# A change to a kernel

A Trainium2 kernel in Tile. Each change is traced through the code before it is run; then its result is given, and at the end why.

## The inputs

From the reference program:

~~~python
D_MODEL = 1024
BATCH = 1
SEQ = 1024
DEPTH = 1
DEC_BATCH = 8
DEC_SEQ = 1
PAST_LEN = 8192
PAGE_SIZE = 128
MIX_WIDTH = 2 * D_MODEL
CONV_CH = MIX_WIDTH // 2
CONV_GROUPS = 16
SHORT_CONV_W = 3
SSM_CH = MIX_WIDTH - CONV_CH
SSM_HEAD_DIM = 64
SSM_HEADS = SSM_CH // SSM_HEAD_DIM
SSM_GROUPS = 2
SSM_STATE = 128
SSM_CONV_W = 4
SSM_CHUNK = 128
XBC_CH = SSM_CH + 2 * SSM_GROUPS * SSM_STATE
IN_COLS = 3 * CONV_CH + SSM_CH + XBC_CH + SSM_HEADS
D_FF = 4 * D_MODEL
ALPHA = (2 * DEPTH) ** 0.25
BETA = (8 * DEPTH) ** -0.25
LN_EPS = 1e-5
RMS_EPS = 1e-5
kernel_name = 'hymba_style_shortconv_mamba2_deepnorm_adaln_step'
_first_inputs = setup_inputs
_narrow_inputs = setup_inputs
~~~

The reference program's inputs, by name, type and shape:

~~~text
x_prompt: float32 [1, 1024, 1024]
x_sample: float32 [8, 1, 1024]
state_conv: float32 [1, 8, 2, 1024]
state_ssm_conv: float32 [1, 8, 3, 1536]
state_ssm: float32 [1, 8, 16, 64, 128]
c_prompt: float32 [1, 1024]
c_sample: float32 [8, 1024]
w_ada: float32 [1, 1024, 6144]
b_ada: float32 [1, 6144]
w_in: float32 [1, 1024, 5648]
conv_w: float32 [1, 3, 1024]
conv_norm_w: float32 [1, 1024]
ssm_conv_w: float32 [1, 4, 1536]
ssm_conv_b: float32 [1, 1536]
dt_bias: float32 [1, 16]
a_log: float32 [1, 16]
d_skip: float32 [1, 16]
ssm_norm_w: float32 [1, 1024]
w_out: float32 [1, 2048, 1024]
ln1_g: float32 [1, 1024]
ln1_b: float32 [1, 1024]
w_up: float32 [1, 1024, 4096]
w_down: float32 [1, 4096, 1024]
ln2_g: float32 [1, 1024]
ln2_b: float32 [1, 1024]
~~~

## The kernel

This version passes the check below. Lines that stand in the diff are not repeated here, as marked.

~~~python
from contextlib import ExitStack
import numpy as np
import concourse.bacc as bacc
import concourse.bass as bass
import concourse.tile as tile
from concourse import mybir
from concourse.bass_utils import run_bass_kernel_spmd
F32 = mybir.dt.float32
F32R = mybir.dt.float32r
AF = mybir.ActivationFunctionType
ALU = mybir.AluOpType
PSUM = bass.MemoryType.PSUM
DRAM = bass.MemoryType.DRAM
P = 128
D = 1024
TP = 1024
NS = 8
T = TP + NS
NB = 3
BW = T // NB
KD = D // P
HEADS = 16
HD = 64
NST = 128
DFF = 4096
EPS = 1e-5
ALPHA = 2.0 ** 0.25
V_CONVW = 0
V_CNORM = V_CONVW + 24
V_SCW = V_CNORM + 8
V_SCB = V_SCW + 48
V_DSK = V_SCB + 12
V_SNORM = V_DSK + 8
V_G1 = V_SNORM + 8
V_B1 = V_G1 + 8
V_G2 = V_B1 + 8
V_B2 = V_G2 + 8
# ... lines 38 to 44 stand in the diff
def blk(ap, lo, hi):
    return ap[:, lo * BW:hi * BW].rearrange("p (b n) -> p b n", n=BW)
def build(tc, ctx, a):
    nc = tc.nc
    dma = nc.sync.dma_start
    act = nc.scalar.activation
    ts = nc.vector.tensor_scalar
    tt = nc.vector.tensor_tensor
    stt = nc.vector.scalar_tensor_tensor
    mm = nc.tensor.matmul
# ... lines 55 to 61 stand in the diff
        uid[0] += 1
        return f"{s}_{uid[0]}"
    def slab(tag, dt=F32):
        return sp.tile([P, T], dt, tag=tag, name=nm(tag), bufs=SLOTS.get(tag, 1))
    def tmp(w=T):
# ... lines 67 to 94 stand in the diff
        stt(y, w, 1.5, y, op0=ALU.add, op1=ALU.mult)
    def vc(base, j):
        return vec[:, base + j:base + j + 1]
    def wsplit(src, w=1024, tags=None):
        def part(tag, dt):
            if tags is None:
                return sp.tile([P, w], dt, tag=tag, name=nm(tag), bufs=2)
            tag = tags["raw whi wlo".split().index(tag)]
            return sp.tile([P, w], dt, tag=tag, name=nm(tag), bufs=SLOTS.get(tag, 1))
        raw = part("raw", F32)
        dma(raw, src)
        hi = part("whi", F32R)
        nc.scalar.copy(hi, raw)
        lo = part("wlo", F32R)
        tt(lo, raw, hi, op=ALU.subtract)
        return hi, lo
    order = [("win", m) for m in [40, 41, 42, 43] + list(range(32, 40))]
    for j in range(8):
        order += [("win", 8 + j), ("win", 16 + j), ("win", j)]
    order += [("win", 24 + j) for j in range(8)]
    order += [("wout", 0, m) for m in range(8)]
    resident = {}
    for b in range(NB):
        for m in range(8):
            if b and m % 2 == 0:
                continue
            order.append(("wout", 1, m) + ((("raw", f"S{m}", f"S{m + 1}"),) if m % 2 == 0 else ()))
    for f in range(NFA):
        order += [("wup", 4 * f + i) for i in range(4)] + [("wda", f, mp) for mp in range(4)]
    spare = [f"U{i}" for i in range(8, 14)] + ["C0", "C1", "C2", "C3", "G", "G"]
    for f in range(NFB):
        order += [("wup", 4 * NFA + 6 * f + i) for i in range(6)]
        for m in range(8):
            tags = ("raw", spare[2 * m - 4], spare[2 * m - 3])
            order.append(("wdb", f, m) + ((tags,) if f == NFB - 1 and m > 1 else ()))
    ahead = []
    def prefetch():
        if order:
            name, *ix = order.pop(0)
            tags = ix.pop() if isinstance(ix[-1], tuple) else None
            src = a[name]
            for i in ix:
                src = src[i]
            ahead.append(((name, *ix), wsplit(src, 768 if name == "wdb" else 1024, tags)))
    def weights(*key):
        if not ahead:
            prefetch()
        got, w = ahead.pop(0)
        assert got == key, (got, key)
        prefetch()
        return w
    def split(src, thi, tlo):
        nc.scalar.copy(thi, src)
        tt(tlo, src, thi, op=ALU.subtract)
    def cols(ap, b):
        return ap[:, b * BW:(b + 1) * BW]
    def term(ps, w, x, i, n, b):
        ko, xh, xl = x
        w_h, w_l = (t[:, ko * P:(ko + 1) * P] for t in w)
        for q, (wt, xt) in enumerate(((w_h, xh), (w_h, xl), (w_l, xh))):
            mm(ps[:, :BW], wt, cols(xt, b), start=(i == 0 and q == 0), stop=(i == n - 1 and q == 2))
    def product(w, ks, evac, blocks=range(NB)):
        for b in blocks:
            ps = psm()
# ... lines 159 to 225 stand in the diff
    sct = const("sct", (P, 8 * NS * 2))
# ... lines 227 to 240 stand in the diff
        nc.gpsimd.memset(t[:, 0:taps - 1], 0.0)
        body = t[:, taps - 1:taps - 1 + T]
        tail = t[:, taps - 1 + T:w].rearrange("p (b k) -> p b k", k=taps)
        return t, w, body, tail
    def convolve(t, w, taps, tail, state, wt, out_p, out_s):
        nc.gpsimd.tensor_copy(tail[:, :, 0:taps - 1], state)
# ... lines 247 to 253 stand in the diff
        nc.gpsimd.tensor_copy(out_s, tail[:, :, 1:taps])
        first = taps - 1 + T
        nc.gpsimd.tensor_copy(r[:, TP:T], r[:, first:first + NS * taps].rearrange("p (b k) -> p b k", k=taps)[:, :, 0]
                              if first + NS * taps <= n else
                              r[:, first:first + (NS - 1) * taps + 1:taps])
        return r
    sst4 = sst.rearrange("p (i b k) -> p i b k", i=12, k=3)
    sct4 = sct.rearrange("p (i b k) -> p i b k", i=8, k=2)
    def xbc(i, dst):
        t, w, body, tail = padded(4)
# ... lines 264 to 288 stand in the diff
    for b in range(NB):
        pd = psm()
        for k in range(KD):
            for q, x in enumerate((uh[k], ul[k])):
                mm(pd[:32, :BW], wds[:, k, :], cols(x, b), start=(k == 0 and q == 0), stop=(k == KD - 1 and q == 1))
# ... lines 294 to 381 stand in the diff
    def hview(ap):
        return ap.rearrange("p (h d) -> p h d", d=HD)
    def ssd_pre(c):
        sl = slice(c * P, (c + 1) * P)
        xg = [sp.tile([P, 2, 512], F32, tag="xg", name=nm("xg"), bufs=2) for _ in range(2)]
        pc = pss()
        for g in range(2):
            mm(pc[:, g * P:(g + 1) * P], bc[g][:, sl], bc[2 + g][:, sl], start=True, stop=True)
        cbm = sp.tile([P, 2, P], F32, tag="cbm", name=nm("cbm"))
        tt(cbm, pc[:, :2 * P].rearrange("p (g s) -> p g s", s=P), tri.unsqueeze(1).to_broadcast([P, 2, P]), op=ALU.mult)
        pb = pss()
        for g in range(2):
            nc.tensor.transpose(pb[:, g * P:(g + 1) * P], bc[g][:, sl], ident)
        bt = sp.tile([P, 2 * P], F32, tag="bt", name=nm("bt"))
        nc.scalar.copy(bt, pb[:, :2 * P])
        Gs = []
        for g in range(2):
            G = sp.tile([P, 8, P], F32, tag="G", name=nm("G"), bufs=2)
            for q in range(2):
# ... lines 401 to 410 stand in the diff
                    mm(o, lowr, dl.rearrange("p h s -> p (h s)"), start=False, stop=True)
                act(G[:, 4 * q:4 * q + 4, :].rearrange("p h s -> p (h s)"), pg, AF.Exp)
            tt(G, G, cbm[:, g].unsqueeze(1).to_broadcast([P, 8, P]), op=ALU.mult)
            px = pss()
            for i in range(4):
                nc.tensor.transpose(px[:, i * P:(i + 1) * P], xs[4 * g + i][:, sl], ident)
            tt(hview(xg[g][:, 0]), hview(px), heads(dt0, c, g), op=ALU.mult)
            tt(hview(xg[g][:, 1]), hview(px), heads(e2, c, g), op=ALU.mult)
            Gs.append(G)
        return xg, bt, Gs
    def ssd_main(c, pre):
        sl = slice(c * P, (c + 1) * P)
        xg, bt, Gs = pre
        yt = sp.tile([P, D], F32, tag="yt", name=nm("yt"))
        for g in range(2):
            gs = slice(g * 512, (g + 1) * 512)
            if c:
                po = pss()
                mm(po, bc[2 + g][:, sl], st[:, gs], start=True, stop=True)
                tt(hview(yt[:, gs]), hview(po), heads(e1, c, g), op=ALU.mult)
            py = pss()
            for h in range(8):
                mm(py[:, h * HD:(h + 1) * HD], Gs[g][:, h, :], xg[g][:, 0, h * HD:(h + 1) * HD], start=True, stop=True)
            if c:
                tt(yt[:, gs], yt[:, gs], py, op=ALU.add)
            else:
                nc.scalar.copy(yt[:, gs], py)
            pst = pss()
            mm(pst, bt[:, g * P:(g + 1) * P], xg[g][:, 1], start=True, stop=True)
            if c:
                tt(hview(st[:, gs]), hview(st[:, gs]), heads(e3, c, g), op=ALU.mult)
# ... lines 442 to 447 stand in the diff
                nc.tensor.transpose(pt[:, i * P:(i + 1) * P], yt[:, g * 512 + i * P:g * 512 + (i + 1) * P], ident)
            for i in range(4):
                x = xs[4 * g + i][:, sl]
                stt(x, x, vc(V_DSK, 4 * g + i), pt[:, i * P:(i + 1) * P], op0=ALU.mult, op1=ALU.add)
    ycd = [dp.tile([P, T], F32, tag=f"ycd{j}", name=f"ycd{j}") for j in range(8)]
    def stat(dst, w, src, n, b0=0, b1=NB):
        for b in range(b0, b1):
            c = slice(b * BW, (b + 1) * BW)
            pn = pss()
            mm(pn[:, :BW], w, src[:, c], start=True, stop=True)
            act(dst[:, c], pn[:, :BW], AF.Identity, bias=eps, scale=1.0 / n)
    def gated(j):
        gc = tmp()
# ... lines 461 to 467 stand in the diff
    def gated_norm(j, y):
        sq = tmp()
# ... lines 470 to 492 stand in the diff
        return [slab(t, F32R) for t in tags]
    kc = []
    def conv_operand(k):
        y = tmp()
        dma(y, ycd[k])
        h, l = pair(early[k] if k < 4 else (f"U{2 * k}", f"U{2 * k + 1}"))
        split(y, h, l)
        kc.append((k, h, l))
    for g in range(2):
        for j in range(4 * g, 4 * g + 4):
            sz = tmp()
            project(24 + j, lambda b, ps: act(cols(sz, b), ps, AF.Silu))
            if 2 <= j < 6:
                conv_operand(j - 2)
            tt(xs[j], xs[j], sz, op=ALU.mult)
            if j % 4 == 0:
                acc = slab("yc")
                act(acc, xs[j], AF.Square)
            else:
                act(sz, xs[j], AF.Square)
                nc.gpsimd.tensor_tensor(acc, acc, sz, op=ALU.add)
        if g:
            for k in range(4, 8):
# ... lines 516 to 526 stand in the diff
        stt(dst[:, lo:hi], ps[:, :hi - lo], mod[:, row + m, 0:1], dst[:, lo:hi], op0=ALU.mult, op1=ALU.add)
        if b == NB - 1:
            gs = sp.tile([P, NS], F32, tag="gs", name=nm("gs"))
            tt(gs, ps[:, hi - lo:], mod[:, row + m, 1:9], op=ALU.mult)
            tt(dst[:, TP:T], dst[:, TP:T], gs, op=ALU.add)
    for m in range(8):
        dma(x1[m], a["xT"][m])
        act(x1[m], x1[m], AF.Copy, scale=ALPHA)
        product(weights("wout", 0, m), kc, lambda b, ps: gate_add(x1[m], ps, M_G1, m, b))
    ks = []
    for k in range(8):
        h, l = pair(("yc", "yc") if k == 0 else early[k - 1] if k < 5 else (f"U{2 * k - 2}", f"U{2 * k - 1}"))
        split(xs[k], h, l)
        ks.append((k, h, l))
    class Norm:
        def __init__(self, x, tags):
            self.x = x
            self.base, self.s, self.q = [slab(t) for t in tags]
        def add(self, m, b0, b1):
# ... lines 546 to 573 stand in the diff
            rsqrt(self.q[:, c], w[:, c], tmp()[:, c])
        def apply(self, m, b0, b1):
            c = slice(b0 * BW, b1 * BW)
            x = self.x[m]
            tt(x[:, c], x[:, c], self.base[:, c], op=ALU.subtract)
            tt(x[:, c], x[:, c], self.q[:, c], op=ALU.mult)
    va = mod[:, M_SC2:M_SC2 + 8, :]
    vb = mod[:, M_SH2:M_SH2 + 8, :]
    vw = tmp(72).rearrange("p (k c) -> p k c", c=9)
    g1b = vec[:, V_G1:V_G1 + 8].unsqueeze(2).to_broadcast([P, 8, 9])
    b1b = vec[:, V_B1:V_B1 + 8].unsqueeze(2).to_broadcast([P, 8, 9])
    tt(vw, va, b1b, op=ALU.mult)
    tt(vb, vb, vw, op=ALU.add)
    tt(va, va, g1b, op=ALU.mult)
    agb = cp.tile([P, 16], F32, tag="agb", name="agb")
    ts(agb, vec[:, V_G1:V_G1 + 16], ALPHA, None, op0=ALU.mult)
    ln1 = Norm(x1, ("st", "U14", "U15"))
    vh = [h for _, h, _ in ks]
    vl = [l for _, _, l in ks]
    def normed(k, b):
        c = slice(b * BW, (b + 1) * BW)
        cpr = slice(b * BW, min((b + 1) * BW, TP))
        ln1.apply(k, b, b + 1)
        v = tmp()
        act(v[:, cpr], x1[k][:, cpr], AF.Identity, scale=va[:, k, 0:1], bias=vb[:, k, 0:1])
        if b == NB - 1:
# ... lines 600 to 605 stand in the diff
        for m in range(8):
            if b == 0 or m % 2:
                wo[m] = weights("wout", 1, m)
            product(wo[m], ks, lambda b, ps: gate_add(x1[m], ps, M_G1, m, b), (b,))
# ... lines 610 to 618 stand in the diff
    def hidden_start(i):
        nonlocal hn
        h, l = pair(ht[hn % len(ht)])
        hn += 1
        r = tmp()
        def evac(b, ps):
            x = cols(r, b)
            act(x, ps, AF.Relu)
            tt(x, x, x, op=ALU.mult)
            split(x, cols(h, b), cols(l, b))
        return weights("wup", i), evac, (h, l)
    def hidden(i):
        w, evac, hl = hidden_start(i)
        product(w, kv, evac)
        return hl
    for f in range(NFA):
        kh = []
        if f == 0:
            two = [hidden_start(i) for i in range(2)]
            for b in range(NB):
                for w, evac, _ in two:
                    product(w, kv, evac, (b,))
            kh = [t[2] for t in two]
        kh += [hidden(4 * f + i) for i in range(len(kh), 4)]
        for mp in range(4):
            w = weights("wda", f, mp)
            for m in (2 * mp, 2 * mp + 1):
                product(w, [(4 * (m % 2) + i, h, l) for i, (h, l) in enumerate(kh)],
                        lambda b, ps: gate_add(x1[m], ps, M_G2, m, b))
    for f in range(NFB):
        kh = [hidden(4 * NFA + 6 * f + i) for i in range(6)]
        kf = [(i, h, l) for i, (h, l) in enumerate(kh)]
        if f < NFB - 1:
            for m in range(8):
                product(weights("wdb", f, m), kf, lambda b, ps: gate_add(x1[m], ps, M_G2, m, b))
            continue
        ln2 = Norm(x1, ("xg", "xg", "yc"))
# ... lines 656 to 662 stand in the diff
            for m in range(8):
                if b == 0:
                    wd.append(weights("wdb", f, m))
                product(wd[m], kf, lambda b, ps: gate_add(x1[m], ps, M_G2, m, b), (b,))
                ln2.add(m, b, b + 1)
                if b:
                    output(m, b - 1)
            ln2.finish(b, b + 1)
        for m in range(8):
            output(m, NB - 1)
_OUT = {
    "o_y": (8, P, T),
    "o_ncp": (P, 8, 2),
    "o_ncs": (P, 8, NS, 2),
    "o_nsp": (P, 12, 3),
    "o_nss": (P, 12, NS, 3),
    "o_st": (P, D),
    "o_ssm": (8, P, NS, NST),
}
def kernel(**inputs):
    g = {k: np.asarray(v) for k, v in inputs.items()}
    c_ = np.ascontiguousarray
    f32 = np.float32
    def cols(v):
        return v.reshape(-1, P).T
    a = {}
    a["xT"] = c_(np.concatenate([g["x_prompt"][0], g["x_sample"][:, 0]], 0).T).reshape(KD, P, T)
    cc = np.concatenate([g["c_prompt"], g["c_sample"]], 0)
    a["cT"] = c_(cc.reshape(9, KD, P).transpose(2, 1, 0)).reshape(P, 72)
    wa = g["w_ada"][0]
    order = []
    for q in range(4):
        order.append(np.concatenate([wa[:, 256 * q:256 * q + 256], wa[:, D + 256 * q:D + 256 * q + 256]], 1))
    for n in range(4, 12):
        order.append(wa[:, 512 * n:512 * n + 512])
    wa = np.stack(order)
    a["wada"] = c_(wa.reshape(12, 4, 2, P, 512).transpose(0, 1, 3, 2, 4)).reshape(12, 4, P, 1024)
    wi = g["w_in"][0]
    a["win"] = c_(wi[:, :44 * P].reshape(KD, P, 44, P).transpose(2, 1, 0, 3)).reshape(44, P, 1024)
    a["wdt"] = c_(wi[:, 44 * P:].reshape(KD, P, 16).transpose(1, 0, 2)).reshape(P, 128)
    a["wout"] = c_(g["w_out"][0].reshape(2, 8, P, 8, P).transpose(0, 3, 2, 1, 4)).reshape(2, 8, P, 1024)
    a["wup"] = c_(g["w_up"][0].reshape(KD, P, 32, P).transpose(2, 1, 0, 3)).reshape(32, P, 1024)
    wd, cut = g["w_down"][0], 4 * NFA * P
    a["wda"] = c_(wd[:cut].reshape(NFA, 4, P, 4, 2, P).transpose(0, 3, 2, 4, 1, 5)).reshape(NFA, 4, P, 1024)
    a["wdb"] = c_(wd[cut:].reshape(NFB, 6, P, 8, P).transpose(0, 3, 2, 1, 4)).reshape(NFB, 8, P, 768)
    a["vec"] = c_(np.concatenate(
        [cols(g["conv_w"][0].reshape(-1)), cols(g["conv_norm_w"][0]), cols(g["ssm_conv_w"][0].reshape(-1)),
         cols(g["ssm_conv_b"][0]), cols(np.repeat(g["d_skip"][0], HD)), cols(g["ssm_norm_w"][0]),
         cols(g["ln1_g"][0]), cols(g["ln1_b"][0]), cols(g["ln2_g"][0]), cols(g["ln2_b"][0]),
         cols(g["b_ada"][0])], 1))
    row = np.concatenate([g["dt_bias"][0], g["a_log"][0]])
    both = np.stack([g["dt_bias"][0], g["a_log"][0]], 1)
    a["dtv"] = c_(np.concatenate([np.broadcast_to(row, (P, 32)), np.tile(both, (8, 1))], 1))
    a["sct"] = c_(g["state_conv"][0].reshape(NS, 2, 8, P).transpose(3, 2, 0, 1)).reshape(P, -1)
    a["sst"] = c_(g["state_ssm_conv"][0].reshape(NS, 3, 12, P).transpose(3, 2, 0, 1)).reshape(P, -1)
    a["ssm"] = c_(g["state_ssm"][0].reshape(NS, 8, P, NST).transpose(1, 2, 0, 3))
    i, j = np.arange(P)[:, None], np.arange(P)[None, :]
    a["tri"] = (i <= j).astype(f32)
    a["low"] = (i > j).astype(f32)
# ... lines 722 to 728 stand in the diff
    for n, s in _OUT.items():
        aps[n] = nc.dram_tensor(n, s, F32, kind="ExternalOutput").ap()
    with tile.TileContext(nc) as tc:
        with ExitStack() as ctx:
            build(tc, ctx, aps)
    r = run_bass_kernel_spmd(nc, [{"in_" + n: v for n, v in a.items()}], core_ids=[0]).results[0]
    y = r["o_y"].reshape(D, T).T
    return (
        c_(y[:TP]).reshape(1, TP, D),
        c_(y[TP:]).reshape(NS, 1, D),
        c_(r["o_ncp"].transpose(2, 1, 0)).reshape(1, 1, 2, D),
        c_(r["o_nsp"].transpose(2, 1, 0)).reshape(1, 1, 3, 12 * P),
        c_(r["o_st"].T).reshape(1, 1, HEADS, HD, NST),
        c_(r["o_ncs"].transpose(2, 3, 1, 0)).reshape(1, NS, 2, D),
        c_(r["o_nss"].transpose(2, 3, 1, 0)).reshape(1, NS, 3, 12 * P),
        c_(r["o_ssm"].transpose(2, 0, 1, 3)).reshape(1, NS, HEADS, HD, NST),
    )
~~~

## The check

Each version is built for the chip and then run in the instruction-level simulator with its race detector on. The run must end, and the outputs must be finite and agree with the reference within bounds. A version can fail by a data race, a semaphore race, a deadlock, NaN or inf, wrong values, a read of memory that it has not written, or a refusal by the build. The simulator fills memory that was never written with NaN and refuses most reads of bytes that still belong to an earlier tile. Tile gives a tile its slot at its first write; tiles of one tag take their slots in the order in which the code first writes them, while other ready work may be reordered; a deadlock over slots is found when the kernel is built.

## Change 1, to the kernel above

~~~diff
--- before.py
+++ after.py
@@ -38,7 +38,7 @@
 V_BADA = V_B2 + 8
 NV = V_BADA + 48
 M_SH1, M_SC1, M_G1, M_SH2, M_SC2, M_G2 = (8 * i for i in range(6))
-MMB = 5
+MMB = 4
 SLOTS = {"raw": 2, "whi": 2, "wlo": 2, "G": 2, "xg": 2, "yc": 2}
 NFB = 2
 NFA = (DFF // P - 6 * NFB) // 4
@@ -55,7 +55,7 @@
     cp = ctx.enter_context(tc.tile_pool(name="cp", bufs=1))
     sp = ctx.enter_context(tc.tile_pool(name="sp", bufs=1))
     pm = ctx.enter_context(tc.tile_pool(name="pm", bufs=MMB, space=PSUM))
-    pq = ctx.enter_context(tc.tile_pool(name="pq", bufs=8 - MMB, space=PSUM))
+    pq = ctx.enter_context(tc.tile_pool(name="pq", bufs=7 - MMB, space=PSUM))
     dp = ctx.enter_context(tc.tile_pool(name="dp", bufs=1, space=DRAM))
     uid = [0]
     def nm(s):
@@ -67,28 +67,36 @@
         return sp.tile([P, w], F32, tag="t", name=nm("t"), bufs=4)
     def psm():
         return pm.tile([P, 512], F32, tag="mm", name=nm("mm"))
+    def psa():
+        return pq.tile([P, 512], F32, tag="ada", name=nm("ada"), bufs=1)
     def pss():
         return pq.tile([P, 512], F32, tag="sm", name=nm("sm"))
     def const(name, shape):
         t = cp.tile(list(shape), F32, tag=name, name=name)
         dma(t, a[name])
         return t
-    cT = const("cT", (P, 72))
+    cT = sp.tile([P, 72], F32, tag="cbm", name="cT")
+    dma(cT, a["cT"])
     vec = const("vec", (P, NV))
-    id9 = const("id9", (18, 9))
+    ident = const("ident", (P, P))
     cs = cp.tile([P, KD, 18], F32R, tag="cs", name="cs")
     cT3 = cT.rearrange("p (k c) -> p k c", c=9)
     nc.scalar.copy(cs[:, :, 0:9], cT3)
     tt(cs[:, :, 9:18], cT3, cs[:, :, 0:9], op=ALU.subtract)
-    bada = cp.tile([P, 48], F32, tag="bada", name="bada")
-    nc.vector.tensor_copy(bada, vec[:, V_BADA:V_BADA + 48])
+    bada = vec[:, V_BADA:V_BADA + 48]
     for t0 in (M_SC1, M_G1, M_SC2, M_G2):
-        lo = t0
-        nc.vector.tensor_scalar_add(bada[:, lo:lo + 8], bada[:, lo:lo + 8], 1.0)
+        nc.vector.tensor_scalar_add(bada[:, t0:t0 + 8], bada[:, t0:t0 + 8], 1.0)
     eps = cp.tile([P, 1], F32, tag="eps", name="eps")
     nc.vector.memset(eps, EPS)
-    def rsqrt(y, v, w):
-        act(y, v, AF.Ln)
+    def after(ins, first):
+        tc.add_manual_dep(ins.ins, first.ins.name, mybir.DependencyInfo(
+            mybir.DependencyClass.NoSync, mybir.DependencyReason.DATA), reason="table")
+    def log_exp_tables():
+        return tc.keep_in_program_order(nc.scalar.preload_act_table_set("natural_log_exp_and_others"))
+    def rsqrt(y, v, w, tables=None):
+        ins = act(y, v, AF.Ln)
+        if tables is not None:
+            after(ins, tables)
         act(y, y, AF.Exp, scale=-0.5)
         act(w, y, AF.Square)
         stt(w, w, -0.5, v, op0=ALU.mult, op1=ALU.mult)
@@ -159,67 +167,68 @@
             for i, x in enumerate(ks):
                 term(ps, w, x, i, len(ks), b)
             evac(b, ps[:, :BW])
+            if not quiet[0]:
+                next(background, None)
     mod = cp.tile([P, 48, 9], F32, tag="mod", name="mod")
-    def ada_part(ps, n, kp, first, last, tags=None):
-        hi, lo = wsplit(a["wada"][n, kp], tags=tags)
-        for k2 in range(2):
-            k = 2 * kp + k2
-            mm(ps[:18, :], cs[:, k, :], hi[:, k2 * 512:(k2 + 1) * 512], start=(first and k2 == 0), stop=False)
-            mm(ps[:18, :], cs[:, k, :], lo[:, k2 * 512:(k2 + 1) * 512], start=False, stop=(last and k2 == 1))
-    def ada_out(sb, rows):
+    def ada_part(ps, k, hi, lo):
+        mm(ps[:18, :], cs[:, k, :], hi, start=(k == 0), stop=False)
+        mm(ps[:18, :], cs[:, k, :], lo, start=False, stop=(k == KD - 1))
+    def ada_out(ps, rows):
+        sb = sp.tile([18, 512], F32, tag="ahi", name=nm("ahi"))
+        nc.scalar.copy(sb, ps[:18, :])
         pt = pss()
         for q in range(4):
-            mm(pt[:, q * 9:(q + 1) * 9], sb[:, q * P:(q + 1) * P], id9, start=True, stop=True)
-        pt3 = pt[:, :36].rearrange("p (q c) -> p q c", c=9)
+            nc.tensor.transpose(pt[:, q * 18:(q + 1) * 18], sb[:, q * P:(q + 1) * P], ident[:18, :18])
+        pt3 = pt[:, :72].rearrange("p (q c) -> p q c", c=18)
         for q0, q1, r in rows:
-            tt(mod[:, r:r + q1 - q0, :], pt3[:, q0:q1, :],
-               bada[:, r:r + q1 - q0].unsqueeze(2).to_broadcast([P, q1 - q0, 9]), op=ALU.add)
+            m = mod[:, r:r + q1 - q0, :]
+            tt(m, pt3[:, q0:q1, 0:9], bada[:, r:r + q1 - q0].unsqueeze(2).to_broadcast([P, q1 - q0, 9]), op=ALU.add)
+            tt(m, m, pt3[:, q0:q1, 9:18], op=ALU.add)
     def ada_later():
         for n in range(4, 12):
-            sb = sp.tile([18, 512], F32, tag="adas", name=nm("adas"))
-            for kp in range(4):
-                ps = pss()
-                ada_part(ps, n, kp, True, True)
-                if kp:
-                    tt(sb, sb, ps[:18, :], op=ALU.add)
-                else:
-                    nc.scalar.copy(sb, ps[:18, :])
-                if kp == 3:
-                    ada_out(sb, ((0, 4, (M_G1, M_SH2, M_SC2, M_G2)[(n - 4) // 2] + 4 * (n % 2)),))
+            ps = psa()
+            for k in range(KD):
+                c = slice((k % 2) * 512, (k % 2 + 1) * 512)
+                hi, lo = wsplit(a["wada"][n, k // 2][:, c], 512, ("raw", "ahi", "alo"))
                 yield
+                ada_part(ps, k, hi, lo)
+            ada_out(ps, ((0, 4, (M_G1, M_SH2, M_SC2, M_G2)[(n - 4) // 2] + 4 * (n % 2)),))
     background = ada_later()
+    quiet = [True]
     uh = [slab(f"U{2 * j}", F32R) for j in range(KD)]
     ul = [slab(f"U{2 * j + 1}", F32R) for j in range(KD)]
     stage = [f"C{i}" for i in range(4)] + ["yc", "yc", "yt", "st"]
     late, ring = [("U12", "U13"), ("U14", "U15")], [("G", "xg")] * 2
-    parts = [("U8", "U9"), ("U10", "U11")] + late + late + ring + late + ring + ring + ring
+    parts = [("U8", "U9"), ("U10", "U11")] + late + late + ring + late + ring + [("S0", "S1"), ("S2", "S3")] + ring
     xin = []
     for q in range(4):
         for j in (2 * q, 2 * q + 1):
             x = slab(f"S{j}")
             dma(x, a["xT"][j])
             xin.append(x)
-        ps = pss()
+        ps = psa()
         for kp in range(4):
             i = 4 * q + kp
-            ada_part(ps, q, kp, kp == 0, kp == 3, (stage[i % 8], *parts[i]))
+            hi, lo = wsplit(a["wada"][q, kp], tags=(stage[i % 8], *parts[i]))
+            for k2 in range(2):
+                c = slice(k2 * 512, (k2 + 1) * 512)
+                ada_part(ps, 2 * kp + k2, hi[:, c], lo[:, c])
         if q < 2:
             prefetch()
-        sb = sp.tile([18, 512], F32, tag="adas", name=nm("adas"))
-        nc.scalar.copy(sb, ps[:18, :])
-        ada_out(sb, ((0, 2, M_SH1 + 2 * q), (2, 4, M_SC1 + 2 * q)))
+        ada_out(ps, ((0, 2, M_SH1 + 2 * q), (2, 4, M_SC1 + 2 * q)))
         for j in (2 * q, 2 * q + 1):
             x, s, b = xin[j], mod[:, M_SC1 + j], mod[:, M_SH1 + j]
+            (nc.gpsimd.tensor_scalar if j % 2 else ts)(
+                x[:, :TP], x[:, :TP], s[:, 0:1], b[:, 0:1], op0=ALU.mult, op1=ALU.add)
             nc.gpsimd.tensor_tensor(x[:, TP:], x[:, TP:], s[:, 1:9], op=ALU.mult)
             nc.gpsimd.tensor_tensor(x[:, TP:], x[:, TP:], b[:, 1:9], op=ALU.add)
-            ts(x[:, :TP], x[:, :TP], s[:, 0:1], b[:, 0:1], op0=ALU.mult, op1=ALU.add)
             split(x, uh[j], ul[j])
     wdt = sp.tile([P, KD * 16], F32, tag="cbm", name="wdt")
     dma(wdt, a["wdt"])
     tri = const("tri", (P, P))
-    low = const("low", (P, P))
+    low = tmp(P)
+    dma(low, a["low"])
     ones = const("ones", (P, P))
-    ident = const("ident", (P, P))
     half = const("half", (P, P))
     id16 = const("id16", (32, 16))
     dtv = const("dtv", (P, 34))
@@ -227,14 +236,15 @@
     sst = const("sst", (P, 12 * NS * 3))
     lowr = cp.tile([P, P], F32R, tag="lowr", name="lowr")
     nc.vector.tensor_copy(lowr, low)
+    low = lowr.bitcast(F32)
     ku = [(k, uh[k], ul[k]) for k in range(KD)]
+    todo = []
     def project(m, evac):
         product(weights("win", m), ku, evac)
-        next(background, None)
+        if todo:
+            todo.pop(0)()
     ncp = cp.tile([P, 8, 2], F32, tag="ncp", name="ncp")
-    ncs = cp.tile([P, 8, NS, 2], F32, tag="ncs", name="ncs")
     nsp = cp.tile([P, 12, 3], F32, tag="nsp", name="nsp")
-    nss = cp.tile([P, 12, NS, 3], F32, tag="nss", name="nss")
     def padded(taps):
         w = taps - 1 + T + NS * taps
         t = tmp(w)
@@ -247,7 +257,7 @@
         nc.gpsimd.tensor_copy(tail[:, :, taps - 1], t[:, taps - 1 + TP:taps - 1 + T])
         n = w - taps + 1
         r = tmp(n)
-        ts(r, t[:, 0:n], wt(0), None, op0=ALU.mult)
+        act(r, t[:, 0:n], AF.Copy, scale=wt(0))
         for k in range(1, taps):
             stt(r, t[:, k:k + n], wt(k), r, op0=ALU.mult, op1=ALU.add)
         nc.gpsimd.tensor_copy(out_p, t[:, TP:TP + taps - 1])
@@ -264,25 +274,25 @@
         project(32 + i, lambda b, ps: nc.scalar.copy(cols(body, b), ps))
         xbc_conv(i, dst, t, w, tail)
     def xbc_conv(i, dst, t, w, tail):
-        r = convolve(t, w, 4, tail, sst4[:, i], lambda k: vc(V_SCW + 12 * k, i), nsp[:, i], nss[:, i])
+        r = convolve(t, w, 4, tail, sst4[:, i], lambda k: vc(V_SCW + 12 * k, i), nsp[:, i], sst4[:, i])
         act(dst, r[:, :T], AF.Silu, bias=vc(V_SCB, i))
     bc = [slab(f"C{i}") for i in range(4)]
     xs = [slab(f"S{j}") for j in range(8)]
     pair0 = [(padded(4), weights("win", 40 + i)) for i in range(2)]
-    banks = [(i, b, psm()) for i, b in ((0, 0), (0, 1), (0, 2), (1, 0), (1, 1))]
+    banks = [(i, b, psm() if i == 0 or b == 0 else pss()) for i, b in ((0, 0), (0, 1), (0, 2), (1, 0), (1, 1), (1, 2))]
     for k in range(KD):
         for i, b, ps in banks:
             term(ps, pair0[i][1], ku[k], k, KD, b)
     for i, b, ps in banks:
         nc.scalar.copy(cols(pair0[i][0][2], b), ps[:, :BW])
-    product(pair0[1][1], ku, lambda b, ps: nc.scalar.copy(cols(pair0[1][0][2], b), ps), range(2, 3))
+    quiet[0] = False
     for i in range(2):
         t, w, body, tail = pair0[i][0]
         xbc_conv(8 + i, bc[i], t, w, tail)
     for i in range(2, 4):
         xbc(8 + i, bc[i])
     wdt3 = wdt.rearrange("p (k h) -> p k h", h=16)
-    wds = sp.tile([P, KD, 32], F32R, tag="dh", name="wds")
+    wds = sp.tile([P, KD, 32], F32R, tag="dh", name="wds", bufs=2)
     nc.scalar.copy(wds[:, :, 0:16], wdt3)
     tt(wds[:, :, 16:32], wdt3, wds[:, :, 0:16], op=ALU.subtract)
     dts = tmp()
@@ -294,88 +304,98 @@
         nc.scalar.copy(cols(dts[:32], b), pd[:32, :BW])
     NC = TP // P
     DW = NC * HEADS + NS
-    pt = pss()
-    for c in range(NC):
-        mm(pt[:, c * 16:(c + 1) * 16], dts[:32, c * P:(c + 1) * P], id16, start=True, stop=True)
-    mm(pt[:16, 128:136], id16, dts[:32, TP:T], start=True, stop=True)
+    def dt_rows(dst, src, bias):
+        tt(dst, src[0], bias, op=ALU.add)
+        tt(dst, dst, src[1], op=ALU.add)
     def small(tag, w=DW, dt=F32, p=P):
         return cp.tile([p, w], dt, tag=tag, name=tag)
-    dt0, dt1, dt2, dt3 = small("dt0"), tmp(DW), tmp(DW), tmp(DW)
+    dt0 = small("dt0")
     nc.vector.memset(dt0, 0.0)
-    tt(dt0[:, :128].rearrange("p (c h) -> p c h", h=16), pt[:, :128].rearrange("p (c h) -> p c h", h=16),
-       dtv[:, 0:16].unsqueeze(1).to_broadcast([P, NC, 16]), op=ALU.add)
-    tt(dt0[:16, 128:136], pt[:16, 128:136], dtv[:16, 32:33].to_broadcast([16, NS]), op=ALU.add)
-    stt(dt1, dt0, -1.0, dt0, op0=ALU.mult, op1=ALU.max)
-    act(dt1, dt1, AF.Exp, scale=-1.0)
-    ea = cp.tile([P, 34], F32, tag="ea", name="ea")
-    act(ea, dtv, AF.Exp)
-    ts(dt2, dt1, 2.0, None, op0=ALU.add)
-    nc.vector.reciprocal(dt2, dt2)
-    tt(dt1, dt1, dt2, op=ALU.mult)
-    tt(dt2, dt1, dt1, op=ALU.mult)
-    nterm = 9
-    ts(dt3, dt2, 1.0 / (2 * nterm + 1), 1.0 / (2 * nterm - 1), op0=ALU.mult, op1=ALU.add)
-    for n in range(nterm - 2, -1, -1):
-        tt(dt3, dt3, dt2, op=ALU.mult)
-        ts(dt3, dt3, 1.0 / (2 * n + 1), None, op0=ALU.add)
-    tt(dt3, dt3, dt1, op=ALU.mult)
-    ts(dt0, dt0, 0.0, None, op0=ALU.max)
-    stt(dt0, dt3, 2.0, dt0, op0=ALU.mult, op1=ALU.add)
     dta = small("dta")
-    stt(dta[:, :128].rearrange("p (c h) -> p c h", h=16), dt0[:, :128].rearrange("p (c h) -> p c h", h=16), -1.0,
-        ea[:, 16:32].unsqueeze(1).to_broadcast([P, NC, 16]), op0=ALU.mult, op1=ALU.mult)
     dds = cp.tile([16, 2 * NS], F32, tag="dds", name="dds")
-    nc.vector.tensor_copy(dds[:, 0:NS], dt0[:16, 128:136])
-    stt(dds[:, NS:], dt0[:16, 128:136], -1.0, ea[:16, 33:34].to_broadcast([16, NS]), op0=ALU.mult, op1=ALU.mult)
-    act(dds[:, NS:], dds[:, NS:], AF.Exp)
     dah = small("dah", 128, F32R)
     dal = small("dal", 128, F32R)
-    split(dta[:, :128], dah, dal)
     e1, e2, e3 = small("e1", 128), small("e2", 128), small("e3", 128)
-    for dst, w in ((e1, tri), (e2, low), (e3, ones)):
-        pe = pss()
-        mm(pe[:, :128], w, dta[:, :128], start=True, stop=True)
-        act(dst, pe[:, :128], AF.Exp)
-    tt(e2, e2, dt0[:, :128], op=ALU.mult)
-    pt = pss()
-    for i in range(4):
-        nc.tensor.transpose(pt[:NS, i * P:(i + 1) * P], bc[i][:, TP:T], ident)
-    bcs = tmp(512)[:NS]
-    nc.scalar.copy(bcs, pt[:NS, :])
+    ddx = cp.tile([P, 8, 16], F32, tag="ddx", name="ddx")
     bcd = dp.tile([NS, 512], F32, tag="bcd", name="bcd")
-    dma(bcd, bcs)
-    pdd = pss()
-    sel = tmp()
-    nc.vector.tensor_copy(sel[:16, :D].rearrange("p (h d) -> p h d", d=HD),
-                          id16[:16, :].unsqueeze(2).to_broadcast([16, HEADS, HD]))
-    for j in range(8):
-        mm(pdd[:, j * 16:(j + 1) * 16], sel[:16, j * P:(j + 1) * P], dds, start=True, stop=True)
-    ddx = cp.tile([P, 8, 16], F32, tag="ddx", name="ddx")
-    nc.scalar.copy(ddx, pdd[:, :128].rearrange("p (j c) -> p j c", c=16))
-    def sample_step(g):
-        bb = sp.tile([P, NS, P], F32, tag="G", name=nm("G"), bufs=2)
-        cb = sp.tile([P, NS, P], F32, tag="G", name=nm("G"), bufs=2)
-        dma(bb, bcd[:, g * P:(g + 1) * P].partition_broadcast(P))
-        dma(cb, bcd[:, (2 + g) * P:(3 + g) * P].partition_broadcast(P))
-        for j in range(4 * g, 4 * g + 4):
-            s0 = sp.tile([P, NS, NST], F32, tag="xg", name=nm("xg"), bufs=2)
-            w0 = sp.tile([P, NS, NST], F32, tag="xg", name=nm("xg"), bufs=2)
-            dma(s0, a["ssm"][j])
-            xdt = sp.tile([P, NS], F32, tag="xdt", name=nm("xdt"))
-            x = xs[j][:, TP:T]
-            tt(xdt, x, ddx[:, j, 0:NS], op=ALU.mult)
-            tt(s0, s0, ddx[:, j, NS:].unsqueeze(2).to_broadcast([P, NS, NST]), op=ALU.mult)
-            nc.gpsimd.tensor_tensor(w0, bb, xdt.unsqueeze(2).to_broadcast([P, NS, NST]), op=ALU.mult)
-            tt(s0, s0, w0, op=ALU.add)
-            dma(a["o_ssm"][j], s0)
-            nc.gpsimd.tensor_tensor(w0, s0, cb, op=ALU.mult)
-            ys = sp.tile([P, NS], F32, tag="ys", name=nm("ys"))
-            nc.vector.tensor_reduce(ys, w0, axis=mybir.AxisListType.X, op=ALU.add)
-            stt(x, x, vc(V_DSK, j), ys, op0=ALU.mult, op1=ALU.add)
+    def dt_start():
+        pt = pss()
+        for c in range(NC):
+            nc.tensor.transpose(pt[:, c * 32:(c + 1) * 32], dts[:32, c * P:(c + 1) * P], ident[:32, :32])
+        p4 = pt[:, :256].rearrange("p (c q h) -> p c q h", q=2, h=16)
+        dt_rows(dt0[:, :128].rearrange("p (c h) -> p c h", h=16), (p4[:, :, 0], p4[:, :, 1]),
+                dtv[:, 0:16].unsqueeze(1).to_broadcast([P, NC, 16]))
+        mm(pt[:16, 256:264], id16, dts[:32, TP:T], start=True, stop=True)
+        tt(dt0[:16, 128:136], pt[:16, 256:264], dtv[:16, 32:33].to_broadcast([16, NS]), op=ALU.add)
+        softplus()
+        act(dtv, dtv, AF.Exp)
+        stt(dta[:, :128].rearrange("p (c h) -> p c h", h=16), dt0[:, :128].rearrange("p (c h) -> p c h", h=16), -1.0,
+            dtv[:, 16:32].unsqueeze(1).to_broadcast([P, NC, 16]), op0=ALU.mult, op1=ALU.mult)
+        nc.vector.tensor_copy(dds[:, 0:NS], dt0[:16, 128:136])
+        stt(dds[:, NS:], dt0[:16, 128:136], -1.0, dtv[:16, 33:34].to_broadcast([16, NS]), op0=ALU.mult, op1=ALU.mult)
+        act(dds[:, NS:], dds[:, NS:], AF.Exp)
+        split(dta[:, :128], dah, dal)
+    def dt_sums():
+        for dst, w in ((e1, tri), (e2, low), (e3, ones)):
+            pe = pss()
+            mm(pe[:, :128], w, dta[:, :128], start=True, stop=True)
+            act(dst, pe[:, :128], AF.Exp)
+        tt(e2, e2, dt0[:, :128], op=ALU.mult)
+    def sample_rows():
+        pt = pss()
+        for i in range(4):
+            nc.tensor.transpose(pt[:NS, i * P:(i + 1) * P], bc[i][:, TP:T], ident)
+        bcs = tmp(512)[:NS]
+        nc.scalar.copy(bcs, pt[:NS, :])
+        dma(bcd, bcs)
+        pdd = pss()
+        sel = tmp()
+        nc.vector.tensor_copy(sel[:16, :D].rearrange("p (h d) -> p h d", d=HD),
+                              id16[:16, :].unsqueeze(2).to_broadcast([16, HEADS, HD]))
+        for j in range(8):
+            mm(pdd[:, j * 16:(j + 1) * 16], sel[:16, j * P:(j + 1) * P], dds, start=True, stop=True)
+        nc.scalar.copy(ddx, pdd[:, :128].rearrange("p (j c) -> p j c", c=16))
+    def softplus():
+        dt1, dt2, dt3 = tmp(DW), tmp(DW), tmp(DW)
+        stt(dt1, dt0, -1.0, dt0, op0=ALU.mult, op1=ALU.max)
+        act(dt1, dt1, AF.Exp, scale=-1.0)
+        ts(dt2, dt1, 2.0, None, op0=ALU.add)
+        nc.vector.reciprocal(dt2, dt2)
+        tt(dt1, dt1, dt2, op=ALU.mult)
+        tt(dt2, dt1, dt1, op=ALU.mult)
+        nterm = 9
+        ts(dt3, dt2, 1.0 / (2 * nterm + 1), 1.0 / (2 * nterm - 1), op0=ALU.mult, op1=ALU.add)
+        for n in range(nterm - 2, -1, -1):
+            tt(dt3, dt3, dt2, op=ALU.mult)
+            ts(dt3, dt3, 1.0 / (2 * n + 1), None, op0=ALU.add)
+        tt(dt3, dt3, dt1, op=ALU.mult)
+        ts(dt0, dt0, 0.0, None, op0=ALU.max)
+        stt(dt0, dt3, 2.0, dt0, op0=ALU.mult, op1=ALU.add)
+    wide = {}
+    def sample_step(j):
+        g = j // 4
+        if j % 4 == 0:
+            for i, nme in ((g, "b"), (2 + g, "c")):
+                wide[nme] = sp.tile([P, NS, P], F32, tag="G", name=nm("G"), bufs=2)
+                dma(wide[nme], bcd[:, i * P:(i + 1) * P].partition_broadcast(P))
+        s0, w0 = (sp.tile([P, NS, NST], F32, tag="xg", name=nm("xg"), bufs=2) for _ in range(2))
+        dma(s0, a["ssm"][j])
+        xdt = sp.tile([P, NS], F32, tag="xdt", name=nm("xdt"))
+        x = xs[j][:, TP:T]
+        ptt = nc.gpsimd.tensor_tensor
+        ptt(s0, s0, ddx[:, j, NS:].unsqueeze(2).to_broadcast([P, NS, NST]), op=ALU.mult)
+        ptt(xdt, x, ddx[:, j, 0:NS], op=ALU.mult)
+        ptt(w0, wide["b"], xdt.unsqueeze(2).to_broadcast([P, NS, NST]), op=ALU.mult)
+        tt(s0, s0, w0, op=ALU.add)
+        dma(a["o_ssm"][j], s0)
+        ptt(w0, s0, wide["c"], op=ALU.mult)
+        ys = sp.tile([P, NS], F32, tag="ys", name=nm("ys"))
+        nc.vector.tensor_reduce(ys, w0, axis=mybir.AxisListType.X, op=ALU.add)
+        stt(x, x, vc(V_DSK, j), ys, op0=ALU.mult, op1=ALU.add)
+    dt_start()
+    todo += [dt_sums, sample_rows] + [lambda j=j: sample_step(j) for j in range(8)]
     for i in range(8):
         xbc(i, xs[i])
-        if i == 3:
-            sample_step(0)
     st = sp.tile([P, D], F32, tag="st", name="st")
     def heads(ap, c, g):
         return ap[:, c * 16 + 8 * g:c * 16 + 8 * g + 8].unsqueeze(2).to_broadcast([P, 8, HD])
@@ -401,10 +421,10 @@
                 pg = pss()
                 for r in range(2):
                     h0 = c * 16 + 8 * g + 4 * q + 2 * r
-                    dh = sp.tile([P, 2, P], F32R, tag="dh", name=nm("dh"))
-                    dl = sp.tile([P, 2, P], F32R, tag="dl", name=nm("dl"))
+                    dh = sp.tile([P, 2, P], F32R, tag="dh", name=nm("dh"), bufs=2)
+                    dl = sp.tile([P, 2, P], F32R, tag="dl", name=nm("dl"), bufs=2)
                     for d, src in ((dh, dah), (dl, dal)):
-                        tt(d, tri.unsqueeze(1).to_broadcast([P, 2, P]),
+                        nc.gpsimd.tensor_tensor(d, tri.unsqueeze(1).to_broadcast([P, 2, P]),
                            src[:, h0:h0 + 2].unsqueeze(2).to_broadcast([P, 2, P]), op=ALU.mult)
                     o = pg[:, r * 256:(r + 1) * 256]
                     mm(o, lowr, dh.rearrange("p h s -> p (h s)"), start=True, stop=False)
@@ -442,6 +462,9 @@
                 tt(st[:, gs], st[:, gs], pst, op=ALU.add)
             else:
                 nc.scalar.copy(st[:, gs], pst)
+        return yt
+    def ssd_end(c, yt):
+        sl = slice(c * P, (c + 1) * P)
         for g in range(2):
             pt = pss()
             for i in range(4):
@@ -461,7 +484,7 @@
         project(8 + j, lambda b, ps: nc.scalar.copy(cols(gc, b), ps))
         t, w, body, tail = padded(3)
         project(16 + j, lambda b, ps: tt(cols(body, b), ps, cols(gc, b), op=ALU.mult))
-        r = convolve(t, w, 3, tail, sct4[:, j], lambda k: vc(V_CONVW + 8 * k, j), ncp[:, j], ncs[:, j])
+        r = convolve(t, w, 3, tail, sct4[:, j], lambda k: vc(V_CONVW + 8 * k, j), ncp[:, j], sct4[:, j])
         y = slab("yc")
         project(j, lambda b, ps: tt(cols(y, b), ps, cols(r, b), op=ALU.mult))
         return y
@@ -470,23 +493,25 @@
         act(sq, y, AF.Square)
         stat(sq, half, sq, HD)
         rs = tmp()
-        rsqrt(rs, sq, tmp())
+        rsqrt(rs, sq, tmp(), tables)
         stt(y, y, vc(V_CNORM, j), rs, op0=ALU.mult, op1=ALU.mult)
         dma(ycd[j], y)
+    tables = log_exp_tables()
     y = gated(0)
-    sample_step(1)
     pre = ssd_pre(0)
     for c in range(NC):
-        ssd_main(c, pre)
+        yt = ssd_main(c, pre)
         if c + 1 < NC:
             pre = ssd_pre(c + 1)
+        ssd_end(c, yt)
+        if c + 1 < NC:
             y1 = gated(c + 1)
         gated_norm(c, y)
         y = y1
     dma(a["o_nsp"], nsp)
-    dma(a["o_nss"], nss)
+    dma(a["o_nss"], sst4)
     dma(a["o_ncp"], ncp)
-    dma(a["o_ncs"], ncs)
+    dma(a["o_ncs"], sct4)
     dma(a["o_st"], st)
     early = [("C0", "C1"), ("C2", "C3"), ("G", "G"), ("xg", "xg")]
     def pair(tags):
@@ -516,11 +541,12 @@
                 conv_operand(k)
         stat(acc, ones, acc, 512)
         rs = tmp()
-        rsqrt(rs, acc, tmp())
+        rsqrt(rs, acc, tmp(), log_exp_tables())
         for j in range(4 * g, 4 * g + 4):
             stt(xs[j], xs[j], vc(V_SNORM, j), rs, op0=ALU.mult, op1=ALU.mult)
     for _ in background:
         pass
+    quiet[0] = True
     x1 = [slab(f"U{m}") for m in range(8)]
     def gate_add(dst, ps, row, m, b):
         lo, hi = b * BW, min((b + 1) * BW, TP)
@@ -546,28 +572,32 @@
             c = slice(b0 * BW, b1 * BW)
             x = self.x[m]
             if m == 0:
-                self.total(self.base, x, P, b0, b1)
+                self.total(self.base, (x,), P, b0, b1)
             tt(x[:, c], x[:, c], self.base[:, c], op=ALU.subtract)
             if m == 0:
                 act(self.q[:, c], x[:, c], AF.Square)
-            else:
-                w = tmp()
-                act(w[:, c], x[:, c], AF.Square)
-                nc.gpsimd.tensor_tensor(self.q[:, c], self.q[:, c], w[:, c], op=ALU.add)
-                if m == 1:
-                    tt(self.s[:, c], self.x[0][:, c], x[:, c], op=ALU.add)
-                else:
-                    tt(self.s[:, c], self.s[:, c], x[:, c], op=ALU.add)
-        def total(self, dst, src, n, b0, b1):
+                return
+            w = tmp()
+            act(w[:, c], x[:, c], AF.Square)
+            if m == 7:
+                self.last = w
+                return
+            nc.gpsimd.tensor_tensor(self.q[:, c], self.q[:, c], w[:, c], op=ALU.add)
+            tt(self.s[:, c], (self.s if m > 1 else self.x[0])[:, c], x[:, c], op=ALU.add)
+        def total(self, dst, srcs, n, b0, b1, bias=None):
             for b in range(b0, b1):
                 c = slice(b * BW, (b + 1) * BW)
                 pn = pss()
-                mm(pn[:, :BW], ones, src[:, c], start=True, stop=True)
-                act(dst[:, c], pn[:, :BW], AF.Copy, scale=1.0 / n)
+                for i, src in enumerate(srcs):
+                    mm(pn[:, :BW], ones, src[:, c], start=(i == 0), stop=(i == len(srcs) - 1))
+                if bias is None:
+                    act(dst[:, c], pn[:, :BW], AF.Copy, scale=1.0 / n)
+                else:
+                    act(dst[:, c], pn[:, :BW], AF.Identity, scale=1.0 / n, bias=bias)
         def finish(self, b0, b1):
             c = slice(b0 * BW, b1 * BW)
-            self.total(self.base, self.s, D, b0, b1)
-            stat(self.q, ones, self.q, D, b0, b1)
+            self.total(self.base, (self.s, self.x[7]), D, b0, b1)
+            self.total(self.q, (self.q, self.last), D, b0, b1, eps)
             w = self.s
             act(w[:, c], self.base[:, c], AF.Square)
             tt(w[:, c], self.q[:, c], w[:, c], op=ALU.subtract)
@@ -600,6 +630,8 @@
             tt(v[:, TP:], x1[k][:, TP:], va[:, k, 1:9], op=ALU.mult)
             tt(v[:, TP:], v[:, TP:], vb[:, k, 1:9], op=ALU.add)
         split(v[:, c], vh[k][:, c], vl[k][:, c])
+    def rescale(k, b):
+        c = slice(b * BW, (b + 1) * BW)
         act(x1[k][:, c], x1[k][:, c], AF.Identity, scale=agb[:, k:k + 1], bias=agb[:, 8 + k:9 + k])
     wo = {}
     for b in range(NB):
@@ -610,9 +642,12 @@
             ln1.add(m, b, b + 1)
             if b:
                 normed(m, b - 1)
+                rescale(m, b - 1)
         ln1.finish(b, b + 1)
     for k in range(8):
         normed(k, NB - 1)
+    for k in range(8):
+        rescale(k, NB - 1)
     kv = [(k, vh[k], vl[k]) for k in range(8)]
     ht = [("S0", "S1"), ("S2", "S3"), ("S4", "S5"), ("S6", "S7"), ("U14", "U15"), ("yt", "st")]
     hn = 0
@@ -656,7 +691,10 @@
         def output(m, b):
             c = slice(b * BW, (b + 1) * BW)
             ln2.apply(m, b, b + 1)
-            act(x1[m][:, c], x1[m][:, c], AF.Identity, scale=vc(V_G2, m), bias=vc(V_B2, m))
+            if b == NB - 1 and m % 2:
+                ts(x1[m][:, c], x1[m][:, c], vc(V_G2, m), vc(V_B2, m), op0=ALU.mult, op1=ALU.add)
+            else:
+                act(x1[m][:, c], x1[m][:, c], AF.Identity, scale=vc(V_G2, m), bias=vc(V_B2, m))
             dma(a["o_y"][m, :, c], x1[m][:, c])
         wd = []
         for b in range(NB):
@@ -722,7 +760,6 @@
     a["ones"] = np.ones((P, P), f32)
     a["ident"] = np.eye(P, dtype=f32)
     a["half"] = (i // HD == j // HD).astype(f32)
-    a["id9"] = np.tile(np.eye(9, dtype=f32), (2, 1))
     a["id16"] = np.tile(np.eye(16, dtype=f32), (2, 1))
     nc = bacc.Bacc("TRN2", target_bir_lowering=False, num_devices=1)
     aps = {n: nc.dram_tensor("in_" + n, v.shape, F32, kind="ExternalInput").ap() for n, v in a.items()}
~~~

### Trace

1. Hunks, in order.
- MMB 5→4: pool `pm` has 4 banks; `pq` is `7 - MMB` = 3 for "sm", plus a new "ada" tag with 1.
- `cT` moves to tag "cbm"; `ident` loads early; `id9`, `bada`, `ea`, `ncs`, `nss`, "adas" go.
- `rsqrt` takes a table-load edge.
- `product` steps `background` unless `quiet[0]`.
- ada: transposes, half-width chunks, tags "ahi"/"alo", staging on S0..S3.
- Odd-`j` scaling goes to gpsimd; `low` becomes a view of `lowr`.
- `convolve`: first tap on ACT, states updated in place.
- Six open `banks`; dt work in closures; `sample_step` per `j` through `todo`.
- dh/dl get 2 slots on gpsimd; `ssd_end` is split off; Norm defers m = 7; `rescale` is split off; `output` partly on DVE.

2. PSUM: 4 + 3 + 1 = 8 banks of 2 KiB, exactly the eight that exist. `banks` takes psm for (0,0),(0,1),(0,2),(1,0), which is 4, and pss for (1,1),(1,2), which is 2 of 3. Each of the six open groups has its own bank, so no `start` clears another's bits (the Trainium skill's PSUM page: a first matmul clears a whole bank over its quadrants). `quiet[0]` is still True there, so no ada work intervenes.

3. Does the ada group survive interleaving? `ps = psa()` is held across eight yields. Its bank is only its own; `start=(k == 0)` and `stop=(k == KD - 1)` bracket one group of 32 matmuls in the prologue and in `ada_later` alike (8 k, two instructions, each giving 18 rows of hi and residual). `ada_out` transposes [18,128] into pt[:, q*18...] with `ident[:18, :18]`; 4*18 = 72 columns. Columns 0:9 plus 9:18 are added with bada, which equals the old stacked identity sum. Each `tt` has one PSUM input.

4. Tag "ahi", one slot: chunk k's `hi` is written before the yield and read after it; chunk k+1's is written only after `ada_part(k)`. `sb` comes after k = 7's matmuls, and the next n's hi after the transposes. No tile waits on a later one. Could `background` be left unfinished when its rows are read? 64 yields are needed, and `for _ in background: pass` drains it before M_G1 is used. The generator does not call `product`, so it cannot re-enter itself.

5. Prologue staging: `parts` indices 0–3 are U8..U15, 4,5 late, 6,7 ring, 8,9 late, 10,11 ring, 12 (S0,S1), 13 (S2,S3), 14,15 ring. Index 12 is q = 3, kp = 0; xin[0..3] were split at q = 0 and 1, so S0..S3 are free by then. U12..U15 are last staged at i = 9 (q = 2); uh[6], ul[6], uh[7] and ul[7] are written at the end of q = 3. Index 1's U10/U11 come before uh[5] at q = 2. First-write order holds.

6. `bada` is a view of vec, incremented in place for four ranges; vec's V_BADA columns have no other printed reader. gpsimd's `tensor_scalar` reads x, s, b in SBUF only, so its lack of PSUM access is respected. `cT` in "cbm" is read by the cs writes before `wdt` takes the slot, and `wdt` before ssd_pre's cbm.

7. `low = tmp(P)` is loaded and copied to lowr, then `low` names lowr's bits. Its entries are 0 and 1, so the rounding loses nothing. `dt_sums` closes over the rebound name and runs later.

8. `convolve` with state and out_s the same: the first copy moves state into `tail`, the last writes `tail[:, :, 1:taps]` back. Each index i is visited once. `o_nss` from sst4 is [P,12,8,3] and `o_ncs` from sct4 is [P,8,8,2]; both match `_OUT`. The ACT first tap uses a per-partition scale, an operand that the ScalarE page lists for ACTIVATE; n columns of t are all written (memset, body, tail).

9. dt path: eight transposes fill 256 columns as (c q h); q = 0 and 1 are rows 0–15 and 16–31, added separately. Then `mm(pt[:16, 256:264]...)` clears bits only, not data, and `dt_rows` is ordered before it on that bank. `act(dtv, dtv, AF.Exp)` overwrites dtv after its bias columns 0:16 and 32 were read; later reads are 16:32 and 33. `softplus` is defined before `dt_start()` is called. tmp use: dts plus three = 4 slots, with dts already finished.

10. `todo` by trips: xbc(0) runs dt_sums, xbc(1) sample_rows, xbc(2) step 0, ..., xbc(7) step 5; gated(0) has three projects, which run 6 and 7. Step j reads xs[j], written at trip j, two trips earlier. bcd is written at trip 1, before step 0's broadcasts. `wide` is refilled at j = 0 and 4; the two G slots free after step 3. All steps precede `ssd_pre(0)`, which wants G and xg. In trip 1 the tmps t, bcs, sel, r number 4.

11. SSD: yt(c) is read in `ssd_end(c)` before main(c+1) writes the single yt slot. pre(c+1) reads slice c+1 of xs, while ssd_end(c) writes slice c. xg, G, bt were last read in main(c). dh/dl on gpsimd multiply a 0/1 mask by already rounded values in SBUF.

12. Norm: s holds x0..x6 and `(self.s, self.x[7])` adds x7; q holds squares 0..6 and `self.last` the seventh. Is last still alive at finish? The intervening `normed(7, b-1)` takes one more tmp of 4, and last is freed by finish's matmul. `normed(7, b-1)` and `rescale` touch only block b-1's columns of x1[7]. Every rescale precedes the M_G2 additions.

13. Space per partition, padded to 32 bytes. Slabs: 16 U + 8 S + 4 C + 2 yc + yt + st + 2 G + 2 xg = 36 × 4128 = 148608. raw/whi/wlo: 6 × 4096 = 24576. t: 4 × 4288 = 17152. cbm 1024, bt 1024, ahi 2048, alo 2048, dh 2048, dl 2048, three small tiles 96. Sum 200672. cp: vec 768, ident 512, cs 576, eps 32, mod 1728, tri/ones/half 1536, id16 64, dtv 160, sct 512, sst 1152, lowr 512, ncp 64, nsp 160, dt0 and dta 1088, dds 64, dah/dal 1024, e1–e3 1536, ddx 512, agb 64 = 12064. Total 212736 against about 212,800: under 100 bytes spare, so it fits on printed lines, narrowly.

14. Table edge: `after` makes Ln follow an earlier ACT load; both are on one queue and the load precedes in program order, so no cycle appears. Whether the two helper calls exist in the builder is not shown.

15. Forecast: no fault was followed to a failure. The riskiest new access is the space-tight "ahi"/"alo" chunk carried across a yield, closed by `ada_part(ps, k, hi, lo)` preceding the next `wsplit`. What remains is the margin of under 100 bytes and the builder's acceptance of the new calls. A pass is expected.

Verdict before the run: it passes the check (chance of passing: 77 in 100).

### Result

The version passed the check.

## Why change 1 passed

A near version deadlocked:

~~~text
DeadlockException: Deadlock detected!
Tile U0_1093_6620 (needed by I-6628, InstDMACopy from kernel.py::560) is waiting for a slot of tag 'U0' of pool 'sp' (bufs=1); all of that tag's slots are held by U0_1_85.
Tile U1_1094_6621 (needed by I-6717, InstDMACopy from kernel.py::560) is waiting for a slot of tag 'U1' of pool 'sp' (bufs=1); all of that tag's slots are held by U1_9_93.
Tile U2_1095_6622 (needed by I-6806, InstDMACopy from kernel.py::560) is waiting for a slot of tag 'U2' of pool 'sp' (bufs=1); all of that tag's slots are held by U2_2_86.
[cut]
~~~

From that version to this one:

~~~diff
--- before.py
+++ after.py
@@ -394,6 +394,5 @@
         stt(x, x, vc(V_DSK, j), ys, op0=ALU.mult, op1=ALU.add)
     dt_start()
-    todo += [lambda: None, dt_sums, sample_rows]
-    todo += [lambda: None] + [lambda j=j: sample_step(j) for j in range(8)]
+    todo += [dt_sums, sample_rows] + [lambda j=j: sample_step(j) for j in range(8)]
     for i in range(8):
         xbc(i, xs[i])
~~~

The place most easily broken is the length of `todo`. `project` runs `todo.pop(0)()` once per call. The eight `xbc(i, xs[i])` trips give eight pops and `gated(0)` gives three, so 11 come before `pre = ssd_pre(0)`. This version queues 2 + 8 = 10 entries, and `sample_step(7)` is the tenth, in the second project of `gated(0)`.

The near version adds two `lambda: None` entries, making 12. Its twelfth, `sample_step(7)`, runs in the first project of `gated(1)`, after `ssd_pre(0)`, `ssd_main(0)` and `ssd_pre(1)`. Step 7 still reads `wide["b"]` and `wide["c"]`, which hold both "G" slots, so the first `G` of `ssd_pre(0)` cannot be written. `ssd_main(0)` therefore cannot finish with its "xg" tiles, and step 7's own `s0` and `w0` come after them in tag "xg". That is a cycle.

The deciding rule is the stated one that a tag's tiles are first written in code order, with `bufs=2` in the code. The printed message names U0, U1 and U2, held by the first tile of each tag; these are likely downstream, since the later projects still read `uh` and `ul` and `x1` wants those slots. The G/xg pair is not in the printed part.

On a chip. No chip run of this version is shown, and a pass in the simulator leaves that open.

The trace in hindsight. Step 10 decided it: it ran the queue trip by trip and found "All steps precede `ssd_pre(0)`", which is the property the near version loses. It did not state the margin of 10 entries against 11 pops, and step 15 named the "ahi"/"alo" chunk as the riskiest access instead.

Step 3 is false in "one group of 32 matmuls": 8 values of k with two matmuls each make 16.

Step 13's total recounts to 212736 bytes, and the result settles that the build found space. Step 14 rested on helper calls whose definitions are not printed; the result settles that the builder accepts them.

To carry over. When work that holds pool slots is queued to run one entry per later call, count the entries against the calls made before the next user of those tags: here 10 entries against 11 calls before `ssd_pre(0)`.
